# A change to a kernel

A Trainium2 kernel in Tile for eight cores. Each change is traced through the code before it is run; then its result is given, and at the end why.

## The inputs

From the reference program:

~~~python
D_MODEL = 1024
BATCH = 1
SEQ = 512
DEPTH = 2
N_MEM = 256
CONV_CH = D_MODEL // 2
CONV_WIDTH = 31
DIFF_HEADS = 4
DIFF_HEAD_DIM = 64
DIFF_V_DIM = 2 * DIFF_HEAD_DIM
DIFF_QK = DIFF_HEADS * 2 * DIFF_HEAD_DIM
DIFF_WIDTH = DIFF_HEADS * DIFF_V_DIM
IN_COLS = 2 * CONV_CH + 2 * DIFF_QK + DIFF_WIDTH
Q_BLOCK = 128
REL_BUCKETS = 32
REL_MAX_DIST = 128
RWKV_HEAD_DIM = 64
RWKV_HEADS = D_MODEL // RWKV_HEAD_DIM
DECAY_LORA = 64
ICLR_LORA = 64
GATE_LORA = 160
GN_EPS = 64e-5
XATTN_HEADS = 4
XATTN_HEAD_DIM = D_MODEL // XATTN_HEADS
FFN_HIDDEN = 4 * D_MODEL
N_EVEN = (DEPTH + 1) // 2
N_ODD = DEPTH // 2
NORM_EPS = 1e-6
kernel_name = 'hybrid_conv_diffattn_rwkv7_encoder'
~~~

## The kernel

This version passes the check below. Parts that the changes do not touch are left out, as marked.

~~~python
import math
from contextlib import ExitStack
import numpy as np
import concourse.bass as bass
from concourse import mybir
from concourse.kernels.custom_comms import mesh
ALL = ("core_a", "core_b", "hbm")
HEAD = ("core_a", "core_b")
RG = [list(range(8))]
BF = mybir.dt.bfloat16
F16 = mybir.dt.float16
F32 = mybir.dt.float32
ACT = mybir.ActivationFunctionType
OP = mybir.AluOpType
AX = mybir.AxisListType
DBG = None
H3X = False
def input_shard_spec():
    return {
        "rel_bias_table": (None, HEAD),
        "conv_w": (None, None, ALL),
        "conv_b": (None, ALL),
        "rwkv_w_r": (None, None, ALL),
# ... lines 24 to 33 stand in the diff
        "rwkv_k_a": (None, ALL),
        "rwkv_r_k": (None, ALL, None),
        "rwkv_ln_g": (None, ALL),
        "rwkv_ln_b": (None, ALL),
        **({"h3x": (None, None, None, ALL)} if H3X else {}),
        "ffn_w_up": (None, None, ALL),
        "ffn_w_down": (None, ALL, None),
    }
def _buckets():
    rel = np.arange(-511, 512)
    n = np.abs(rel)
    nf = np.maximum(n, 1).astype(np.float32)
    large = 8 + (np.log(nf / np.float32(8)) / np.float32(math.log(16.0)) * np.float32(8)).astype(np.int32)
    large = np.minimum(large, 15)
    b = np.where(rel > 0, 16, 0) + np.where(n < 8, n, large)
    oh = np.zeros((32, 1024), np.float32)
    oh[b, np.arange(1023)] = 1.0
    return oh
def kernel(tc, ins, outs):
    nc = tc.nc
    V, S, G, T, SP = nc.vector, nc.scalar, nc.gpsimd, nc.tensor, nc.sync
    CH = 32
    RS = 1.0 / 16
    NCH = 512 // CH
    oh_d = nc.inline_tensor(_buckets(), name="relpos_onehot")
# ... lines 59 to 66 stand in the diff
    def dbg(name, ap):
        if DBG is None:
            return
        d = nc.dram_tensor("dbg_" + name, list(ap.shape), ap.dtype)
        SP.dma_start(out=d[:], in_=ap)
        DBG.append("dbg_" + name)
    def after(dma, inst):
        if inst is not None:
            tc.add_manual_dep(
                dma.ins,
                inst.ins.name,
                mybir.DependencyInfo(mybir.DependencyClass.Sync, mybir.DependencyReason.DATA),
                reason="pace weight load",
            )
    with (
        tc.sbuf_pool(name="const", bufs=1) as cp,
        tc.sbuf_pool(name="wt", bufs=1) as wp,
# ... lines 84 to 86 left out
    ):
        st = ExitStack()
        l0 = st.enter_context(tc.sbuf_pool(name="l0", bufs=1))
        S.preload_act_table_set("natural_log_exp_and_others")
        pid = SP.partition_id()
        def ps(dtype=F32, name="mm"):
            return pp.tile([128, 512 if dtype == F32 else 1024], dtype, name=name, tag="mm")
        xf = wp.tile([128, 4, 1024], BF, name="xf", tag="u8", bufs=3)
        xv = ins["x"][0].rearrange("(t p) d -> p t d", p=128)
        for t in range(4):
            (SP if t % 2 == 0 else S).dma_start(out=xf[:, t, :], in_=xv[:, t, :])
        bank = cp.tile([128, 128], BF, name="bank")
        V.memset(bank[:], 0.0)
        SP.dma_start(out=bank[0:16, :], in_=ins["norm_mix"].rearrange("l (k p) -> (l k) p", p=128))
        SP.dma_start(out=bank[16:32, :], in_=ins["norm_xattn"].rearrange("l (k p) -> (l k) p", p=128))
        SP.dma_start(out=bank[32:48, :], in_=ins["norm_mem"].rearrange("l (k p) -> (l k) p", p=128))
        SP.dma_start(out=bank[48:64, :], in_=ins["norm_ffn"].rearrange("l (k p) -> (l k) p", p=128))
        SP.dma_start(out=bank[64:72, :], in_=ins["norm_final"].rearrange("(k p) -> k p", p=128))
        SP.dma_start(out=bank[72:120, :], in_=ins["rwkv_mu"].rearrange("o m (k p) -> (o m k) p", p=128))
        win = l0.tile([128, 8, 6, 64], BF, name="win", tag="win")
        w_in = ins["ab_w_in"][0]
        for g in range(4):
            SP.dma_start(
                out=win[:, :, g, :],
                in_=w_in[:, 0:2048].rearrange("(k p) (g c) -> p k g c", p=128, g=4)[:, :, g, bass.ds(pid * 64, 64)],
            )
        xt = l0.tile([64, 1024], BF, name="xt", tag="t2", bufs=2)
        SP.dma_start(out=xt[:], in_=ins["x"][0, bass.ds(pid * 64, 64), :])
        SP.dma_start(
            out=win[:, :, 4:6, :].rearrange("p k a c -> p k (a c)"),
            in_=w_in[:, 2048:2560].rearrange("(k p) (h c) -> p k h c", p=128, c=128)[:, :, bass.ds(pid // 2, 1), :],
        )
        bank2 = cp.tile([128, 128], BF, name="bank2")
        V.memset(bank2[:], 0.0)
        S.dma_start(out=bank2[0:2, :], in_=ins["rwkv_w0"][0])
        S.dma_start(out=bank2[2:4, :], in_=ins["rwkv_a0"][0])
        S.dma_start(out=bank2[4:5, :], in_=ins["rwkv_k_k"][:])
        S.dma_start(out=bank2[5:6, :], in_=ins["rwkv_k_a"][:])
        S.dma_start(out=bank2[6:7, :], in_=ins["rwkv_r_k"].rearrange("o h n -> o (h n)"))
        S.dma_start(out=bank2[7:8, :], in_=ins["rwkv_ln_g"][:])
        S.dma_start(out=bank2[8:9, :], in_=ins["rwkv_ln_b"][:])
        S.dma_start(out=bank2[9:10, :], in_=ins["diff_subln_g"][:])
        cw = ins["conv_w"][0]
        S.dma_start(out=bank2[10:25, :].rearrange("j (two c) -> j two c", two=2), in_=cw[0:30, :].rearrange("(j two) c -> j two c", two=2))
        S.dma_start(out=bank2[25:26, 0:64], in_=cw[30:31, :])
        S.dma_start(out=bank2[26:34, 0:64], in_=ins["conv_ln_g"].rearrange("o (r c) -> (o r) c", c=64))
        S.dma_start(out=bank2[34:42, 0:64], in_=ins["conv_ln_b"].rearrange("o (r c) -> (o r) c", c=64))
        S.dma_start(out=bank2[42:43, 0:64], in_=ins["conv_b"][:])
        S.dma_start(out=bank2[43:44, 0:64], in_=ins["diff_lq1"][:])
        S.dma_start(out=bank2[43:44, 64:128], in_=ins["diff_lq2"][:])
        S.dma_start(out=bank2[44:45, 0:64], in_=ins["diff_lk1"][:])
        S.dma_start(out=bank2[44:45, 64:128], in_=ins["diff_lk2"][:])
        ident = cp.tile([128, 128], BF, name="ident")
        G.memset(ident[:], 1.0)
        G.affine_select(out=ident[:], in_=ident[:], pattern=[[-1, 128]], compare_op=OP.is_equal, fill=0.0, base=0, channel_multiplier=1)
        identh = cp.tile([128, 128], F16, name="identh")
        V.tensor_copy(identh[:], ident[:])
        i64 = cp.tile([128, 128], F16, name="i64")
        V.tensor_scalar(out=i64[:], in0=ident[:], scalar1=64.0, scalar2=None, op0=OP.mult)
        flip = cp.tile([128, 128], BF, name="flip")
        G.memset(flip[:], 1.0)
        G.affine_select(out=flip[:], in_=flip[:], pattern=[[1, 128]], compare_op=OP.is_equal, fill=0.0, base=-127, channel_multiplier=1)
        ohs = l0.tile([32, 1024], BF, name="ohs", tag="t2", bufs=2)
        G.dma_start(out=ohs[:], in_=oh_d[:])
        masks = cp.tile([128, 4, 128], BF, name="masks")
        G.dma_start(out=masks[:], in_=msk_d.rearrange("p (m c) -> p m c", m=4))
        ones = cp.tile([128, 128], BF, name="ones")
        V.memset(ones[:], 1.0)
        bones = cp.tile([128, 128], BF, name="bones")
        V.memset(bones[:], 0.0)
        V.memset(bones[0:64, 0:64], 1.0)
# ... lines 158 to 165 stand in the diff
        V.memset(cst[:, 0:1], 1e-6)
        V.memset(cst[:, 1:2], 1e-5)
        V.memset(cst[:, 2:3], 64e-5 * RS * RS)
        eps6, eps5, epsg = cst[:, 0:1], cst[:, 1:2], cst[:, 2:3]
        gv = cp.tile([128, 128], F32, name="gv")
        gv2 = cp.tile([128, 64], F32, name="gv2")
        t0 = ps(BF)
        T.transpose(t0[:, 0:128], bank[:], ident[:])
        V.tensor_copy(gv[:], t0[:, 0:128])
        t0 = ps(BF)
        T.transpose(t0[:, 0:128], bank2[:], ident[:])
        V.tensor_copy(gv2[:], t0[:, 0:64])
        def rms(h, goff, name, split=False):
            sq = tp.tile([128, 8, 64], BF, name="sq")
            S.activation(sq[:], h[:], ACT.Square)
            hg = tp.tile([128, 8, 64], F32, name="hg")
            V.tensor_tensor(out=hg[:], in0=h[:], in1=gv[:, goff : goff + 8].unsqueeze(2).to_broadcast([128, 8, 64]), op=OP.mult)
# ... lines 183 to 186 left out
            S.activation(rs[:], ss[:, 0:64], ACT.Ln, scale=1.0 / 1024, bias=eps6)
            S.activation(rs[:], rs[:], ACT.Exp, scale=-0.5)
            hn = tp.tile([128, 8, 64], F16, name="hn")
            rb_ = rs[:].unsqueeze(1).to_broadcast([128, 8, 64])
# ... lines 191 to 195 left out
        def split_hl(f):
            hi = tp.tile([128, 8, 64], F16, name="hi")
            S.copy(hi[:], f[:])
            lo = tp.tile([128, 8, 64], F16, name="lo")
            V.tensor_tensor(out=lo[:], in0=f[:], in1=hi[:], op=OP.subtract)
            return hi, lo
        def gather_h(hn, name):
            hall = ap_.tile([128, 8, 512], F16, name="hall", tag="hall")
            mesh.tile_mesh_allgather_device(tc, hall[:], hn[:].rearrange("p k t -> p (k t)"), "R p f -> S p R f", replica_groups=RG)
            return hall[:].rearrange("p r (k t) -> p r k t", k=8)
        def load_big(src, name, inst):
            w = wp.tile([128, 8, 1024], BF, name=name, tag="wbig", bufs=3)
            sv = src.rearrange("(k p) c -> p k c", p=128)
            for q in range(2):
                after(SP.dma_start(out=w[:, 4 * q : 4 * q + 4, :], in_=sv[:, 4 * q : 4 * q + 4, :]), inst)
            return w
        def big(w, *acts):
            o = ps()
            n = 8 * len(acts)
            for d in range(8):
                for i, (a, k) in enumerate((a, k) for a in acts for k in range(8)):
                    T.matmul(o[:, d * 64 : d * 64 + 64], w[:, k, d * 128 : d * 128 + 128], a[:, k, :], start=(i == 0), stop=(i == n - 1))
            return o
        XT = wp.tile([128, 8, 512], BF, name="XT", tag="u8", bufs=3)
        for t in range(4):
            t0 = ps(BF)
            for k in range(8):
                T.transpose(t0[:, k * 128 : k * 128 + 128], xf[:, t, k * 128 : k * 128 + 128], ident[:])
            (S.copy if t % 2 else V.tensor_copy)(XT[:, :, t * 128 : t * 128 + 128], t0[:].rearrange("p (k t) -> p k t", k=8))
        xsq = wp.tile([128, 8, 512], BF, name="xsq", tag="u8", bufs=3)
        for k in range(8):
            if k % 2:
                S.activation(xsq[:, k, :], XT[:, k, :], ACT.Square)
            else:
                V.tensor_tensor(out=xsq[:, k, :], in0=XT[:, k, :], in1=XT[:, k, :], op=OP.mult)
        t0 = ps()
# ... lines 232 to 234 left out
        S.activation(R0[:], t0[:], ACT.Ln, scale=1.0 / 1024, bias=eps6)
        S.activation(R0[:], R0[:], ACT.Exp, scale=-0.5)
        hres = ap_.tile([128, 8, 64], F32, name="hres", tag="hres", bufs=2)
        t0 = ps(BF)
        for k in range(8):
            T.transpose(t0[:, k * 64 : k * 64 + 64], xt[:, k * 128 : k * 128 + 128], ident[0:64, 0:64])
# ... lines 241 to 261 left out
        S.dma_start(out=tabT[:], in_=ins["rel_bias_table"][:])
# ... lines 263 to 267 left out
        S.dma_start(out=fdram[:], in_=fsb[:])
        strip = l0.tile([128, 896], BF, name="strip")
        fap = bass.AP(fdram, 0, [[1, 128], [1, 896]])
        S.dma_start(out=strip[:], in_=fap)
# ... lines 272 to 274 left out
        V.tensor_tensor(out=lp[0:64, 0:1], in0=gv2[0:64, 43:44], in1=gv2[0:64, 44:45], op=OP.mult)
        V.tensor_tensor(out=lp[64:128, 1:2], in0=gv2[64:128, 43:44], in1=gv2[64:128, 44:45], op=OP.mult)
        t0 = ps()
# ... lines 278 to 281 left out
        V.tensor_tensor(out=nlam[:], in0=le[:, 1:2], in1=le[:, 0:1], op=OP.subtract)
        V.tensor_scalar(out=nlam[:], in0=nlam[:], scalar1=-lam_init, scalar2=None, op0=OP.add)
        subg = cp.tile([128, 1], F32, name="subg")
        V.tensor_scalar(out=subg[:], in0=gv2[:, 9:10], scalar1=1.0 - lam_init, scalar2=None, op0=OP.mult)
# ... lines 286 to 294 left out
        V.tensor_tensor(out=ug[:], in0=pu[:], in1=R0[:], op=OP.mult)
        sg = l0.tile([64, 512], F32, name="sg", tag="f2", bufs=3)
        S.activation(sg[:], ug[64:128, :], ACT.Exp, scale=-1.0)
        V.tensor_scalar(out=sg[:], in0=sg[:], scalar1=1e18, scalar2=None, op0=OP.min)
# ... lines 299 to 302 left out
        V.tensor_tensor(out=up[0:64, 15:527], in0=ug[0:64, :], in1=sg[:], op=OP.mult)
        V.tensor_tensor(out=up[64:128, 14:526], in0=ug[0:64, :], in1=sg[:], op=OP.mult)
# ... lines 305 to 307 left out
        V.scalar_tensor_tensor(out=qT[:], in0=pqk[0:64, :], scalar=0.125, in1=R0[0:64, :], op0=OP.mult, op1=OP.mult)
        last0 = V.tensor_tensor(out=kT[:], in0=pqk[64:128, :], in1=R0[64:128, :], op=OP.mult)
# ... lines 310 to 318 left out
        V.tensor_tensor(out=vf[:], in0=pv[:], in1=R0[:], op=OP.mult)
        t0 = ps(F16)
# ... lines 321 to 353 left out
        t0 = ps()
# ... lines 355 to 357 left out
        V.tensor_scalar(out=cmu[:], in0=t0[0:64, 0:64], scalar1=-1.0 / 512, scalar2=None, op0=OP.mult)
        xc = l0.tile([64, 8, 64], F32, name="xc", tag="f2", bufs=3)
        V.tensor_tensor(out=xc[:], in0=crx[:], in1=cmu[:].unsqueeze(1).to_broadcast([64, 8, 64]), op=OP.add)
        xq = l0.tile([64, 8, 64], BF, name="xq", bufs=1)
        S.activation(xq[:], xc[:], ACT.Square)
        t0 = ps()
# ... lines 364 to 368 left out
        V.tensor_tensor(out=xc[:], in0=xc[:], in1=crs[:].unsqueeze(1).to_broadcast([64, 8, 64]), op=OP.mult)
        V.tensor_tensor(out=xc[:], in0=xc[:], in1=gv2[0:64, 26:34].unsqueeze(2).to_broadcast([64, 8, 64]), op=OP.mult)
        V.tensor_tensor(out=xc[:], in0=xc[:], in1=gv2[0:64, 34:42].unsqueeze(2).to_broadcast([64, 8, 64]), op=OP.add)
        xs = l0.tile([64, 8, 64], F32, name="xs", tag="f2", bufs=3)
        S.activation(xs[:], xc[:], ACT.Exp, scale=-1.0)
        V.tensor_scalar(out=xs[:], in0=xs[:], scalar1=1e18, scalar2=None, op0=OP.min)
# ... lines 375 to 384 left out
        after(SP.dma_start(out=memt[:], in_=ins["mem"][0].rearrange("(j p) d -> p j d", p=128)), last0)
# ... lines 386 to 437 left out
        V.scalar_tensor_tensor(out=dv[:], in0=ov[:, :, 1, :], scalar=nlam[:], in1=ov[:, :, 0, :], op0=OP.mult, op1=OP.add)
        dq = l0.tile([128, 256], BF, name="dq", bufs=1)
        S.activation(dq[:], dv[:].rearrange("p h t -> p (h t)"), ACT.Square)
        t0 = ps()
# ... lines 442 to 462 left out
        def xattn(l, h, wq, wo):
            hi, lo = rms(h, 16 + 8 * l, f"xn{l}", split=True)
# ... lines 465 to 481 left out
            for s in range(2):
                S.activation(p_[:, 256 * s : 256 * s + 256], s_[:, 256 * s : 256 * s + 256], ACT.Exp, bias=mx[:, s : s + 1], accum_out=sm[:, s : s + 1])
# ... lines 484 to 486 left out
            for s in range(2):
                V.tensor_scalar(out=p_[:, 256 * s : 256 * s + 256], in0=p_[:, 256 * s : 256 * s + 256], scalar1=sm[:, s : s + 1], scalar2=None, op0=OP.mult)
                for j in range(2):
                    T.transpose(tt[:, (2 * s + j) * 128 : (2 * s + j) * 128 + 128], p_[:, 256 * s + 128 * j : 256 * s + 128 * j + 128], identh[:])
# ... lines 491 to 504 left out
            S.copy(ox[:].rearrange("p k t -> p (k t)"), po[:])
            return residual(big(wo, ox), h)
        def ffn(l, h):
            hn = rms(h, 48 + 8 * l, f"fn{l}")
            HN = gather_h(hn, f"agf{l}")
# ... lines 510 to 513 left out
            for m in range(4):
                o = ps()
                for k in range(8):
                    T.matmul(o[:], wup[l][:, k, m * 128 : m * 128 + 128], HN[:, :, k, :], start=(k == 0), stop=(k == 7))
                rl = fp.tile([128, 512], F32, name="rl", bufs=2)
                S.activation(rl[:], o[:], ACT.Relu, scale=0.125)
                V.tensor_tensor(out=hid[:, m, :], in0=rl[:], in1=rl[:], op=OP.mult)
            fs = fp.tile([128, 8, 8, 64], F16, name="fs")
            for d in range(8):
# ... lines 523 to 525 left out
                ev = S.copy if d % 2 else V.tensor_copy
                first = ev(fs[:, :, d, :], o[:].rearrange("p (s t) -> p s t", s=8))
            fr = fp.tile([128, 8, 512], F16, name="fr")
            mesh.tile_mesh_alltoall_device(tc, fr[:], fs[:].rearrange("p s d t -> p s (d t)"), replica_groups=RG)
# ... lines 530 to 543 left out
        if "h3x" in ins:
# ... lines 545 to 547 left out
            for q in range(3):
                SP.dma_start(out=h3b[:], in_=ins["h3x"][q])
                if q == 0:
                    V.tensor_copy(h3[:], h3b[:])
                else:
                    V.tensor_tensor(out=h3[:], in0=h3[:], in1=h3b[:], op=OP.add)
        wr_ = ins["rwkv_w_r"][0], ins["rwkv_w_k"][0], ins["rwkv_w_v"][0]
        wraw = wp.tile([128, 8, 484], BF, name="wraw", tag="u8", bufs=3)
# ... lines 556 to 582 stand in the diff
        sr = ExitStack()
# ... lines 584 to 651 stand in the diff
        G.memset(smask[:], 1.0)
        G.memset(smask[:, 0, :].rearrange("p (c t) -> p c t", t=CH)[:, :, 0:1], 0.0)
        G.memset(smask[:, 1, :].rearrange("p (c t) -> p c t", t=CH)[:, :, CH - 1 : CH], 0.0)
        hal2 = ap_.tile([128, 8, 512], F16, name="hall", tag="hall")
        AR = hal2[:, 0:4, :].rearrange("p (z r) (q a t) -> p z (r q) a t", z=2, q=2, a=2)
        Bf = rp_.tile([128, 2, 512], F16, name="Bf")
        Kf = rp_.tile([128, 2, 512], F16, name="Kf")
        kd = rp_.tile([128, 2, 512], F16, name="kd")
        wtot = rp_.tile([128, 2, NCH], F32, name="wtot")
        Btok = hal2[:, 4:6, :].rearrange("p z (q t) -> p z q t", q=4)
# ... lines 662 to 670 stand in the diff
            V.tensor_scalar(out=L[:], in0=L[:], scalar1=dc, scalar2=dc, op0=OP.mult, op1=OP.add)
            A = rp_.tile([128, 512], F32, name="A", tag="f512", bufs=5)
            S.activation(A[:], pa[:], ACT.Tanh, scale=0.5, bias=nw0[:, 2 + z : 3 + z])
            V.tensor_scalar(out=A[:], in0=A[:], scalar1=0.5, scalar2=0.5, op0=OP.mult, op1=OP.add)
            c = rp_.tile([128, 512], F32, name="c", tag="f512", bufs=5)
            if z == 0:
                V.tensor_tensor_scan(out=c[:], data0=smask[:, 0, :], data1=L[:], initial=0.0, op0=OP.mult, op1=OP.add)
            else:
                V.tensor_tensor_scan(out=c[:, ::-1], data0=smask[:, 1, ::-1], data1=L[:, ::-1], initial=0.0, op0=OP.mult, op1=OP.add)
            cmid = rp_.tile([128, NCH], F32, name="cmid", tag="cmid", bufs=2)
            cv = c[:].rearrange("p (n t) -> p n t", t=CH)
# ... lines 682 to 688 stand in the diff
            S.activation(Ep[:], c[:], ACT.Exp)
            En = rp_.tile([128, 512], F16, name="En", tag="b512", bufs=5)
            S.activation(En[:], c[:], ACT.Exp, scale=-1.0)
            e = CH - 1 if z == 0 else 0
            wt_ = rp_.tile([128, NCH], F32, name="wt_", tag="wt_", bufs=2)
            V.tensor_copy(wt_[:], cv[:, :, e : e + 1].rearrange("p n t -> p (n t)"))
            if z == 0:
                V.tensor_tensor(out=wt_[:, 0 : NCH - 1], in0=wt_[:, 0 : NCH - 1], in1=cmid[:, 1:NCH], op=OP.add)
# ... lines 697 to 709 stand in the diff
                T.transpose(t0[:, t * 128 : t * 128 + 128], Bf[:, z, t * 128 : t * 128 + 128], identh[:])
                T.transpose(t0[:, 512 + t * 128 : 640 + t * 128], Kf[:, z, t * 128 : t * 128 + 128], identh[:])
            S.copy(Btok[:, z].rearrange("p t c -> p (t c)"), t0[:, 0:512])
# ... lines 713 to 792 stand in the diff
        Pb = rp_.tile([128, 2, NCH, 64], F16, name="Pb")
        for z in range(2):
            pq = ps()
            for h in range(2):
                hs = slice(h * 64, h * 64 + 64)
# ... lines 798 to 807 stand in the diff
            for rg in range(4):
                o = ps()
                for h in range(2):
                    hs = slice(h * 64, h * 64 + 64)
                    rs_ = slice(rg * 32, rg * 32 + 32)
                    for z in range(2):
                        for t in range(4):
                            col = (z * 4 + t) * 64
                            pr_ = prods(z, h, t, rs_, hs)
                            for i_, (l_, r_) in enumerate(pr_):
                                T.matmul(o[hs, col : col + 64], l_, r_, start=(i_ == 0), stop=(i_ == len(pr_) - 1), tile_position=(rg * 32, h * 64))
                banks.append(o[:].rearrange("p (z t j) -> p z t j", z=2, t=4))
            return banks
        for rg, o in enumerate(chunk_mm("P", lambda z, h, t, rs_, hs: [(RB[z, h][rs_, t, 0:64], Btok[rs_, z, t, hs])])):
            V.tensor_tensor(
                out=Pb[:].rearrange("p z (t r) j -> p z t r j", r=4)[:, :, :, rg, :],
                in0=o,
# ... lines 825 to 832 stand in the diff
            V.tensor_tensor(
                out=Zw[:].rearrange("p z (t r) j -> p z t r j", r=4)[:, :, :, rg, :],
                in0=o,
                in1=wtot[:].rearrange("p z (t r) -> p z t r", r=4)[:, :, :, rg].unsqueeze(3).to_broadcast([128, 2, 4, 64]),
                op=OP.mult,
            )
        for i in range(NCH):
            for z in range(2):
                cn = i if z == 0 else NCH - 1 - i
                nx = cn + 1 if z == 0 else cn - 1
                if i == 0:
                    V.tensor_copy(Sb[:, z, nx, :], Zw[:, z, cn, :])
                    continue
                if i < NCH - 1:
                    pst = ps()
                    for h in range(2):
                        hs = slice(h * 64, h * 64 + 64)
                        T.matmul(pst[hs, 0:64], Pb[hs, z, cn, :], Sb[hs, z, cn, :], start=True, stop=True)
                    V.scalar_tensor_tensor(
                        out=Sb[:, z, nx, :], in0=pst[:, 0:64], scalar=wtot[:, z, cn : cn + 1], in1=Zw[:, z, cn, :], op0=OP.mult, op1=OP.add
                    )
                for h in range(2):
                    hs = slice(h * 64, h * 64 + 64)
                    T.matmul(py[hs, cn * CH : cn * CH + CH], Sb[hs, z, cn, :], Qb[hs, z, cn * CH : cn * CH + CH], start=False, stop=False)
# ... lines 857 to 877 stand in the diff
        yrx = rp_.tile([128, 8, 64], F16, name="yrx")
        mesh.tile_mesh_alltoall_device(tc, yrx[:], ysend[:], replica_groups=RG)
        h4 = residual(big(w_o, yrx), h3)
        sr.close()
        dbg("h4", h4[:])
        h5 = xattn(1, h4, wq1, wo1)
        dbg("h5", h5[:])
        h6, _ = ffn(1, h5)
        dbg("h6", h6[:])
        hn = rms(h6, 64, "fin")
        t0 = ps(F16)
        for k in range(8):
            T.transpose(t0[0:64, k * 128 : k * 128 + 128], hn[:, k, :], identh[:])
        fo = ap_.tile([64, 1024], BF, name="fo")
        V.tensor_copy(fo[:], t0[0:64, :])
        fin = wp.tile([64, 8, 1024], BF, name="fin", tag="wbig", bufs=3)
        mesh.tile_mesh_allgather_device(tc, fin[:], fo[:], "R p f -> S p R f", replica_groups=RG)
        SP.dma_start(out=outs[0].rearrange("o (r p) f -> p (o r) f", p=64), in_=fin[:])
~~~

## The check

Each version is built for the chip and then run in the instruction-level simulator with its race detector on. The run must end, and the outputs must be finite and agree with the reference within bounds. A version can fail by a data race, a semaphore race, a deadlock, NaN or inf, wrong values, a read of memory that it has not written, or a refusal by the build. The simulator fills memory that was never written with NaN and refuses most reads of bytes that still belong to an earlier tile. Tile gives a tile its slot at its first write; tiles of one tag take their slots in the order in which the code first writes them, while other ready work may be reordered; a deadlock over slots is found when the kernel is built. The race detector takes semaphore waits and drains, with what follows from them, as order. Queue order serves between TensorE's matmuls and transposes, except in the row-tile case below; on another engine it does not order a compute instruction's write after an earlier compute instruction's read, whatever the distance. It also counts as data races, when nothing orders them, two engines on one PSUM bank and 32-partition quadrant, reads included; two matmuls from different row tiles of one tiling mode into one bank and quadrant; and two Pool instructions in which different Q7 cores both read or both write the same 16 partitions, the cores being counted from each operand's start partition. A wait on an engine's compute instruction covers its earlier compute instructions. Most reads of SBUF or PSUM bytes last written under another tensor's name are refused, padding included.

## Change 1, to the kernel above

~~~diff
--- before.py
+++ after.py
@@ -24,10 +24,8 @@
         "rwkv_w_k": (None, None, ALL),
         "rwkv_w_v": (None, None, ALL),
         "rwkv_w0": (None, None, ALL),
-        "rwkv_w1": (None, None, None, ALL),
         "rwkv_w2": (None, None, None, ALL),
         "rwkv_a0": (None, None, ALL),
-        "rwkv_a1": (None, None, None, ALL),
         "rwkv_a2": (None, None, None, ALL),
         "rwkv_g2": (None, None, ALL),
         "rwkv_k_k": (None, ALL),
@@ -59,8 +57,8 @@
     r_, c_ = np.arange(128)[:, None], np.arange(128)[None, :]
     same = (r_ // CH) == (c_ // CH)
     msk = np.concatenate(
-        [same & (r_ < c_), same & (r_ <= c_), same & (r_ > c_), same & (r_ >= c_)], axis=1
-    ).astype(np.float32)
+        [m.astype(np.float32) * s for m, s in ((same & (r_ < c_), -1), (same & (r_ <= c_), 1), (same & (r_ > c_), -1), (same & (r_ >= c_), 1))], axis=1
+    )
     msk_d = nc.inline_tensor(msk, name="chunk_masks")
     fdram = nc.dram_tensor("relvec", [1, 1024], BF)
     dbgn = []
@@ -158,8 +156,10 @@
         V.memset(bones[64:128, 64:128], 1.0)
         zero = cp.tile([128, 128], BF, name="zero")
         V.memset(zero[:], 0.0)
-        hident = cp.tile([128, 128], BF, name="hident")
-        V.tensor_scalar(out=hident[:], in0=ident[:], scalar1=0.5, scalar2=None, op0=OP.mult)
+        nidh = cp.tile([128, 128], F16, name="nidh")
+        V.tensor_scalar(out=nidh[:], in0=ident[:], scalar1=-1.0, scalar2=None, op0=OP.mult)
+        cent = cp.tile([128, 128], F16, name="cent")
+        V.scalar_tensor_tensor(out=cent[:], in0=bones[:], scalar=-1.0 / 64, in1=ident[:], op0=OP.mult, op1=OP.add)
         ident2 = cp.tile([128, 64], BF, name="ident2")
         V.tensor_tensor(out=ident2[:], in0=ident[:, 0:64], in1=ident[:, 64:128], op=OP.add)
         cst = cp.tile([128, 8], F32, name="cst")
@@ -556,27 +556,31 @@
         G.memset(wraw[:, :, 384:484], 0.0)
         for i in range(3):
             after(SP.dma_start(out=wraw[:, :, i * 128 : i * 128 + 128], in_=wr_[i].rearrange("(k p) c -> p k c", p=128)), last0)
-        for z in range(2):
-            after(SP.dma_start(out=wraw[:, :, 384 + 8 * z : 392 + 8 * z], in_=ins["rwkv_w1"][0, z].rearrange("(k p) c -> p k c", p=128)), last0)
-            after(SP.dma_start(out=wraw[:, :, 416 + 8 * z : 424 + 8 * z], in_=ins["rwkv_a1"][0, z].rearrange("(k p) c -> p k c", p=128)), last0)
+        for i, nm in enumerate(("rwkv_w1", "rwkv_a1")):
+            src = ins[nm][0].rearrange("z (k p) c -> p z k c", p=128)[:, bass.ds(pid // 4, 1), :, bass.ds((pid % 4) * 16, 16)]
+            after(SP.dma_start(out=wraw[:, :, 384 + 32 * i : 400 + 32 * i].unsqueeze(1), in_=src), last0)
         g1v = ins["rwkv_g1"][0].rearrange("(k p) c -> p k c", p=128)
         after(SP.dma_start(out=wraw[:, :, 448:464], in_=g1v[:, :, bass.ds(pid * 16, 16)]), last0)
         after(SP.dma_start(out=wraw[:, :, 480:484], in_=g1v[:, :, bass.ds(pid * 4 + 128, 4)]), last0)
         wB = wp.tile([128, 8, 484], F16, name="wB", tag="u8", bufs=3)
         wA = wp.tile([128, 8, 484], F16, name="wA", tag="u8", bufs=3)
-        for lo, hi, mi in ((0, 128, 0), (128, 256, 2), (256, 384, 3), (384, 416, 1), (416, 448, 4), (448, 484, 5)):
-            mu = gv[:, 72 + 8 * mi : 80 + 8 * mi].unsqueeze(2).to_broadcast([128, 8, hi - lo])
-            G.tensor_tensor(out=wB[:, :, lo:hi], in0=wraw[:, :, lo:hi], in1=mu, op=OP.mult)
-            G.tensor_tensor(out=wA[:, :, lo:hi], in0=wraw[:, :, lo:hi], in1=wB[:, :, lo:hi], op=OP.subtract)
-        lw2 = wp.tile([128, 2, 2, 128], BF, name="lw2")
-        G.memset(lw2[:], 0.0)
+        muh = cp.tile([128, 48], F32, name="muh")
+        muc = cp.tile([128, 48], F32, name="muc")
+        G.tensor_scalar(out=muh[:], in0=gv[:, 72:120], scalar1=0.5, scalar2=None, op0=OP.mult)
+        G.tensor_scalar(out=muc[:], in0=gv[:, 72:120], scalar1=-1.0, scalar2=1.0, op0=OP.mult, op1=OP.add)
+        for lo, hi, mi in ((128, 256, 2), (384, 416, 1), (416, 448, 4), (448, 484, 5), (0, 128, 0), (256, 384, 3)):
+            for w_, m_, e_ in ((wB, muh, V), (wA, muc, G)):
+                e_.tensor_tensor(
+                    out=w_[:, :, lo:hi], in0=wraw[:, :, lo:hi], in1=m_[:, 8 * mi : 8 * mi + 8].unsqueeze(2).to_broadcast([128, 8, hi - lo]), op=OP.mult
+                )
+        lw2 = wp.tile([128, 2, 128], BF, name="lw2")
         lg2 = wp.tile([128, 2, 128], BF, name="lg2")
-        for z in range(2):
-            for i, nm in enumerate(("rwkv_w2", "rwkv_a2")):
-                for r in range(8):
-                    after(SP.dma_start(out=lw2[r * 16 + z * 8 : r * 16 + z * 8 + 8, i, z, :], in_=ins[nm][0, z, r * 8 : r * 8 + 8, :]), last0)
+        G.memset(lg2[:, 1, :], 0.0)
+        for i, nm in enumerate(("rwkv_w2", "rwkv_a2")):
+            after(SP.dma_start(out=lw2[:, i, :], in_=ins[nm][0].rearrange("z r c -> (z r) c")), last0)
         after(SP.dma_start(out=lg2[:, 0, :], in_=ins["rwkv_g2"][0, 0:128, :]), last0)
-        after(SP.dma_start(out=lg2[0:32, 1, :], in_=ins["rwkv_g2"][0, 128:160, :]), last0)
+        for r in range(8):
+            after(SP.dma_start(out=lg2[16 * r : 16 * r + 4, 1, :], in_=ins["rwkv_g2"][0, 128 + 4 * r : 132 + 4 * r, :]), last0)
         w_o = load_big(ins["rwkv_w_o"][0], "w_o", last1)
         wq1 = load_big(ins["xattn_w_q"][1], "wq1", last1)
         wo1 = load_big(ins["xattn_w_o"][1], "wo1", last1)
@@ -584,68 +588,67 @@
         rp_ = sr.enter_context(tc.sbuf_pool(name="rw", bufs=1))
         hn = rms(h3, 8, "rn")
         HN = gather_h(hn, "agr")
-        def shifted(lo, m, i):
-            p1 = ps()
-            for k in range(8):
-                T.matmul(p1[0:m, :], wB[:, k, lo : lo + m], HN[:, :, k, :], start=(k == 0), stop=(k == 7))
-            sb = rp_.tile([128, 514], F16, name="shb")
-            G.memset(sb[:, 0:1], 0.0)
-            G.memset(sb[:, 513:514], 0.0)
-            S.copy(sb[0:m, 1:513], p1[0:m, :])
-            p0 = ps()
-            for k in range(8):
-                T.matmul(p0[0:m, :], wA[:, k, lo : lo + m], HN[:, :, k, :], start=(k == 0), stop=False)
-            T.matmul(p0[0:m, :], hident[0:m, 0:m], sb[0:m, 0:512], start=False, stop=False)
-            T.matmul(p0[0:m, :], hident[0:m, 0:m], sb[0:m, 2:514], start=False, stop=True)
-            return p0
-        kp = shifted(128, 128, 2)
+        hs = wp.tile([128, 8, 8, 64], F16, name="hs", tag="u8", bufs=3)
+        V.tensor_tensor(out=hs[:, 1:8, :, 0:1], in0=HN[:, 0:7, :, 63:64], in1=HN[:, 1:8, :, 1:2], op=OP.add)
+        V.tensor_copy(hs[:, 0, :, 0:1], HN[:, 0, :, 1:2])
+        V.tensor_tensor(out=hs[:, 0:7, :, 63:64], in0=HN[:, 0:7, :, 62:63], in1=HN[:, 1:8, :, 0:1], op=OP.add)
+        V.tensor_copy(hs[:, 7, :, 63:64], HN[:, 7, :, 62:63])
+        for k in range(8):
+            V.tensor_tensor(out=hs[:, :, k, 1:63], in0=HN[:, :, k, 0:62], in1=HN[:, :, k, 2:64], op=OP.add)
+        def shifted(lo, m):
+            o = ps()
+            for k in range(8):
+                T.matmul(o[0:m, :], wA[:, k, lo : lo + m], HN[:, :, k, :], start=(k == 0), stop=False)
+            for k in range(8):
+                T.matmul(o[0:m, :], wB[:, k, lo : lo + m], hs[:, :, k, :], start=False, stop=(k == 7))
+            return o
+        kp = shifted(128, 128)
+        kq = rp_.tile([128, 512], F16, name="kq", tag="b512", bufs=5)
+        S.activation(kq[:], kp[:], ACT.Square, scale=gv2[:, 4:5])
         kT_ = rp_.tile([128, 512], F16, name="kT_")
-        V.tensor_copy(kT_[:], kp[:])
+        S.copy(kT_[:], kp[:])
         kk = rp_.tile([128, 512], F32, name="kk", tag="f512", bufs=5)
         V.tensor_scalar(out=kk[:], in0=kp[:], scalar1=gv2[:, 4:5], scalar2=None, op0=OP.mult)
-        kq = rp_.tile([128, 512], F16, name="kq", tag="b512", bufs=5)
-        S.activation(kq[:], kk[:], ACT.Square)
+        pl = shifted(384, 100)
         t0 = ps()
         T.matmul(t0[:], bones[:], kq[:], start=True, stop=True)
         kr = rp_.tile([128, 512], F32, name="kr", tag="f512", bufs=5)
         V.tensor_scalar(out=kr[:], in0=t0[:], scalar1=1e-24, scalar2=None, op0=OP.max)
         S.activation(kr[:], kr[:], ACT.Ln)
-        S.activation(kr[:], kr[:], ACT.Exp, scale=-0.5)
+        kr_i = S.activation(kr[:], kr[:], ACT.Exp, scale=-0.5)
         kkn = rp_.tile([128, 512], F16, name="kkn")
         V.tensor_tensor(out=kkn[:], in0=kk[:], in1=kr[:], op=OP.mult)
-        nkk = rp_.tile([128, 512], F16, name="nkk")
-        V.tensor_scalar(out=nkk[:], in0=kkn[:], scalar1=-1.0, scalar2=None, op0=OP.mult)
         lsc = cp.tile([128, 1], F32, name="lsc")
-        V.memset(lsc[:], 0.5)
-        V.memset(lsc[0:32, :], 1.0)
-        pl = shifted(384, 100, 0)
+        G.memset(lsc[:], 0.5)
+        G.memset(lsc[0:32, :], 1.0)
         lsg = rp_.tile([128, 512], F32, name="lsg", tag="f512", bufs=5)
-        S.preload_act_table_set("exp_and_others")
-        S.activation(lsg[0:100, :], pl[0:100, :], ACT.Tanh, scale=lsc[0:100, :])
-        lor = [rp_.tile([16, 512], F16, name=f"lor{i}", tag="b512", bufs=5) for i in range(4)]
-        V.tensor_copy(lor[0][:], lsg[0:16, :])
-        V.tensor_copy(lor[1][:], pl[32:48, :])
-        V.tensor_scalar(out=lor[2][:], in0=lsg[64:80, :], scalar1=0.5, scalar2=0.5, op0=OP.mult, op1=OP.add)
-        V.tensor_scalar(out=lor[3][0:4, :], in0=lsg[96:100, :], scalar1=0.5, scalar2=0.5, op0=OP.mult, op1=OP.add)
-        lrx = rp_.tile([128, 4, 512], F16, name="lrx")
-        for i in range(4):
-            n = 16 if i < 3 else 4
-            mesh.tile_mesh_allgather_device(tc, lrx[0 : 8 * n, i, :], lor[i][0:n, :], "R p f -> S (R p) f", replica_groups=RG)
-        rp = shifted(0, 128, 1)
-        rT = rp_.tile([128, 512], F16, name="rT")
-        V.tensor_copy(rT[:], rp[:])
+        ld = S.preload_act_table_set("exp_and_others")
+        after(ld, kr_i)
+        tn = S.activation(lsg[0:100, :], pl[0:100, :], ACT.Tanh, scale=lsc[0:100, :])
+        after(tn, ld)
+        lor = rp_.tile([16, 4, 512], F16, name="lor", tag="a4")
+        G.memset(lor[:, 3, :], 0.0)
+        V.tensor_copy(lor[:, 1, :], pl[32:48, :])
+        V.tensor_copy(lor[:, 0, :], lsg[0:16, :])
+        V.tensor_scalar(out=lor[:, 2, :], in0=lsg[64:80, :], scalar1=0.5, scalar2=0.5, op0=OP.mult, op1=OP.add)
+        V.tensor_scalar(out=lor[0:4, 3, :], in0=lsg[96:100, :], scalar1=0.5, scalar2=0.5, op0=OP.mult, op1=OP.add)
+        lrx = rp_.tile([128, 4, 512], F16, name="lrx", tag="b4")
+        mesh.tile_mesh_allgather_device(tc, lrx[:].rearrange("p i f -> p (i f)"), lor[:].rearrange("p i f -> p (i f)"), "R p f -> S (R p) f", replica_groups=RG)
+        rp = shifted(0, 128)
         rS = rp_.tile([128, 512], F16, name="rS")
-        V.tensor_scalar(out=rS[:], in0=rT[:], scalar1=RS, scalar2=None, op0=OP.mult)
-        vp = shifted(256, 128, 3)
+        S.activation(rS[:], rp[:], ACT.Copy, scale=RS)
+        vp = shifted(256, 128)
         vT = rp_.tile([128, 512], F16, name="vT")
-        V.tensor_copy(vT[:], vp[:])
+        S.copy(vT[:], vp[:])
         t0 = ps(F16)
         for t in range(4):
             T.transpose(t0[:, t * 128 : t * 128 + 128], vT[:, t * 128 : t * 128 + 128], identh[:])
         vtok = rp_.tile([128, 4, 128], F16, name="vtok")
-        V.tensor_scalar(out=vtok[:].rearrange("p t c -> p (t c)"), in0=t0[:, 0:512], scalar1=1.0 / RS, scalar2=None, op0=OP.mult)
+        S.activation(vtok[:].rearrange("p t c -> p (t c)"), t0[:, 0:512], ACT.Copy, scale=1.0 / RS)
         nw0 = cp.tile([128, 4], F32, name="nw0")
         V.tensor_scalar(out=nw0[:], in0=gv2[:, 0:4], scalar1=0.5, scalar2=None, op0=OP.mult)
+        rk16 = cp.tile([128, 1], F32, name="rk16")
+        V.tensor_scalar(out=rk16[:], in0=gv2[:, 6:7], scalar1=1.0 / RS, scalar2=None, op0=OP.mult)
         oka = cp.tile([128, 1], F32, name="oka")
         V.tensor_scalar(out=oka[:], in0=gv2[:, 5:6], scalar1=-1.0, scalar2=1.0, op0=OP.mult, op1=OP.add)
         smask = rp_.tile([128, 2, 512], F16, name="smask")
@@ -662,9 +665,9 @@
         Ktok = hal2[:, 6:8, :].rearrange("p z (q t) -> p z q t", q=4)
         for z in range(2):
             pw = ps()
-            T.matmul(pw[:], lw2[:, 0, z, :], lrx[:, 0, :], start=True, stop=True)
+            T.matmul(pw[:], lw2[64 * z : 64 * z + 64, 0, :], lrx[64 * z : 64 * z + 64, 0, :], start=True, stop=True)
             pa = ps()
-            T.matmul(pa[:], lw2[:, 1, z, :], lrx[:, 1, :], start=True, stop=True)
+            T.matmul(pa[:], lw2[64 * z : 64 * z + 64, 1, :], lrx[64 * z : 64 * z + 64, 1, :], start=True, stop=True)
             L = rp_.tile([128, 512], F32, name="L", tag="f512", bufs=5)
             S.activation(L[:], pw[:], ACT.Tanh, scale=0.5, bias=nw0[:, z : z + 1])
             dc = -0.5 * math.exp(-0.5)
@@ -682,7 +685,7 @@
             V.tensor_copy(cmid[:], cv[:, :, CH // 2 : CH // 2 + 1].rearrange("p n t -> p (n t)"))
             V.tensor_tensor(out=cv, in0=cv, in1=cmid[:].unsqueeze(2).to_broadcast([128, NCH, CH]), op=OP.subtract)
             cm = rp_.tile([128, 512], F32, name="cm", tag="f512", bufs=5)
-            V.tensor_tensor(out=cm[:], in0=c[:], in1=L[:], op=OP.subtract)
+            G.tensor_tensor(out=cm[:], in0=c[:], in1=L[:], op=OP.subtract)
             Em = rp_.tile([128, 512], F16, name="Em", tag="b512", bufs=5)
             S.activation(Em[:], cm[:], ACT.Exp)
             Ep = rp_.tile([128, 512], F16, name="Ep", tag="b512", bufs=5)
@@ -697,13 +700,14 @@
             else:
                 V.tensor_tensor(out=wt_[:, 1:NCH], in0=wt_[:, 1:NCH], in1=cmid[:, 0 : NCH - 1], op=OP.add)
             S.activation(wtot[:, z, :], wt_[:], ACT.Exp)
-            V.tensor_tensor(out=AR[:, z, :, 0, :], in0=nkk[:].rearrange("p (q t) -> p q t", q=4), in1=Em[:].rearrange("p (q t) -> p q t", q=4), op=OP.mult)
+            V.tensor_tensor(out=AR[:, z, :, 0, :], in0=kkn[:].rearrange("p (q t) -> p q t", q=4), in1=Em[:].rearrange("p (q t) -> p q t", q=4), op=OP.mult)
             V.tensor_tensor(out=AR[:, z, :, 1, :], in0=rS[:].rearrange("p (q t) -> p q t", q=4), in1=Ep[:].rearrange("p (q t) -> p q t", q=4), op=OP.mult)
             bz = rp_.tile([128, 512], F16, name="bz", tag="b512", bufs=5)
-            V.tensor_tensor(out=bz[:], in0=kkn[:], in1=A[:], op=OP.mult)
+            G.tensor_tensor(out=bz[:], in0=kkn[:], in1=A[:], op=OP.mult)
             V.tensor_tensor(out=Bf[:, z, :], in0=bz[:], in1=En[:], op=OP.mult)
-            V.tensor_scalar(out=A[:], in0=A[:], scalar1=gv2[:, 5:6], scalar2=oka[:], op0=OP.mult, op1=OP.add)
-            V.tensor_tensor(out=kd[:, z, :], in0=kT_[:], in1=A[:], op=OP.mult)
+            A2 = rp_.tile([128, 512], F32, name="A2", tag="f512", bufs=5)
+            V.tensor_scalar(out=A2[:], in0=A[:], scalar1=gv2[:, 5:6], scalar2=oka[:], op0=OP.mult, op1=OP.add)
+            G.tensor_tensor(out=kd[:, z, :], in0=kT_[:], in1=A2[:], op=OP.mult)
             V.scalar_tensor_tensor(out=Kf[:, z, :], in0=kd[:, z, :], scalar=RS, in1=En[:], op0=OP.mult, op1=OP.mult)
             t0 = ps(F16)
             for t in range(4):
@@ -713,80 +717,82 @@
             V.tensor_copy(Ktok[:, z].rearrange("p t c -> p (t c)"), t0[:, 512:1024])
         pg = ps()
         T.matmul(pg[:], lg2[:, 0, :], lrx[:, 2, :], start=True, stop=False)
-        T.matmul(pg[:], lg2[0:32, 1, :], lrx[0:32, 3, :], start=False, stop=True)
+        T.matmul(pg[:], lg2[:, 1, :], lrx[:, 3, :], start=False, stop=True)
         gt = rp_.tile([128, 512], F16, name="gt")
         S.copy(gt[:], pg[:])
         bo = rp_.tile([128, 512], F16, name="bo", tag="b512", bufs=5)
         ks = rp_.tile([128, 512], F32, name="ks", tag="f512", bufs=5)
         G.tensor_tensor(out=ks[:], in0=kd[:, 0, :], in1=kd[:, 1, :], op=OP.add)
-        V.scalar_tensor_tensor(out=bo[:], in0=rT[:], scalar=gv2[:, 6:7], in1=ks[:], op0=OP.mult, op1=OP.mult)
+        V.scalar_tensor_tensor(out=bo[:], in0=rS[:], scalar=rk16[:], in1=ks[:], op0=OP.mult, op1=OP.mult)
         t0 = ps()
         T.matmul(t0[:], bones[:], bo[:], start=True, stop=True)
         bon = rp_.tile([128, 512], F16, name="bon")
         V.tensor_tensor(out=bon[:], in0=t0[:], in1=vT[:], op=OP.mult)
-        GM, RB = {}, {}
-        for z in range(2):
-            for h in range(2):
-                hs = slice(h * 64, h * 64 + 64)
-                if h == 0:
-                    gmz = wp.tile([128, 2, 4, 3, 128], F16, name="gmz", tag="u8", bufs=3)
-                gm = gmz[:, h]
-                mt1 = rp_.tile([128, 4, 128], F16, name="mt1", tag="mt1", bufs=2)
-                m1 = rp_.tile([128, 4, 128], F16, name="m1", tag="m1", bufs=2)
-                pm = ps()
+        GM, RB, MP, MT = {}, {}, {}, {}
+        groups = [(z, h) for z in range(2) for h in range(2)]
+        for z, h in groups:
+            hs_ = slice(h * 64, h * 64 + 64)
+            if h == 0:
+                gmz = wp.tile([128, 2, 4, 4, 128], F16, name="gmz", tag="u8", bufs=3)
+            gm = gmz[:, h]
+            m1 = rp_.tile([128, 4, 128], F16, name="m1", tag="nm", bufs=8)
+            pm = ps()
+            for t in range(4):
+                tsl = slice(t * 128, t * 128 + 128)
+                pg_ = ps()
+                T.matmul(pg_[:, 0:256], Bf[hs_, z, tsl], AR[hs_, z, t].rearrange("p a t -> p (a t)"), start=True, stop=True)
+                T.matmul(pg_[:, 256:512], Kf[hs_, z, tsl], AR[hs_, z, t].rearrange("p a t -> p (a t)"), start=True, stop=True)
+                T.matmul(pm[:, tsl], AR[hs_, z, t, 0, :], Bf[hs_, z, tsl], start=True, stop=True)
+                mk = masks[:, 2 * z : 2 * z + 2, :].unsqueeze(1).to_broadcast([128, 2, 2, 128])
+                ov_ = gm[:, t].rearrange("p (m a) c -> p m a c", m=2)
+                if t < 3:
+                    V.tensor_tensor(out=ov_, in0=pg_[:].rearrange("p (m a c) -> p m a c", m=2, a=2), in1=mk, op=OP.mult)
+                else:
+                    gr = rp_.tile([128, 512], F32, name="gr", tag="f512", bufs=5)
+                    S.copy(gr[:], pg_[:])
+                    G.tensor_tensor(out=ov_, in0=gr[:].rearrange("p (m a c) -> p m a c", m=2, a=2), in1=mk, op=OP.mult)
+            gr = rp_.tile([128, 512], F32, name="gr", tag="f512", bufs=5)
+            S.copy(gr[:], pm[:])
+            G.tensor_tensor(out=m1[:], in0=gr[:].rearrange("p (t c) -> p t c", t=4), in1=masks[:, 2 - 2 * z, :].unsqueeze(1).to_broadcast([128, 4, 128]), op=OP.mult)
+            GM[z, h] = gm
+            MT[z, h] = [gm[:, t, 0, :] for t in range(4)]
+            MP[z, h] = [m1[:, t, :] for t in range(4)]
+        for z, h in groups:
+            hs_ = slice(h * 64, h * 64 + 64)
+            pr = ps()
+            for t in range(4):
+                T.matmul(pr[:, t * 128 : t * 128 + 64], AR[hs_, z, t, 0, :], nidh[hs_, hs_], start=True, stop=True)
+                T.matmul(pr[:, t * 128 + 64 : t * 128 + 128], GM[z, h][:, t, 2, :], vtok[:, t, hs_], start=True, stop=True)
+            rb = rp_.tile([128, 4, 128], F16, name="rb", tag="rb", bufs=8)
+            S.copy(rb[:].rearrange("p t c -> p (t c)"), pr[:])
+            RB[z, h] = rb
+        lev = int(math.log2(CH))
+        for li in range(lev):
+            for z, h in groups:
+                MTp, Mp, rb = MT[z, h], MP[z, h], RB[z, h]
+                if li < lev - 1:
+                    pt_ = ps()
+                    for t in range(4):
+                        T.matmul(pt_[:, t * 128 : t * 128 + 128], Mp[t], MTp[t], start=True, stop=True)
+                    nmt = rp_.tile([128, 4, 128], F16, name="nmt", tag="nmt", bufs=8)
+                    V.tensor_copy(nmt[:].rearrange("p t c -> p (t c)"), pt_[:])
+                    MT[z, h] = [nmt[:, t, :] for t in range(4)]
+                    if li < lev - 2:
+                        pm_ = ps()
+                        for t in range(4):
+                            T.matmul(pm_[:, t * 128 : t * 128 + 128], MTp[t], Mp[t], start=True, stop=True)
+                        nm = rp_.tile([128, 4, 128], F16, name="nm", tag="nm", bufs=8)
+                        (V.tensor_copy if h else S.copy)(nm[:].rearrange("p t c -> p (t c)"), pm_[:])
+                        MP[z, h] = [nm[:, t, :] for t in range(4)]
+                pr = ps()
+                T.matmul(pr[:], identh[:], rb[:].rearrange("p t c -> p (t c)"), start=True, stop=False)
                 for t in range(4):
-                    tsl = slice(t * 128, t * 128 + 128)
-                    pg_ = ps()
-                    T.matmul(pg_[:, 0:256], Bf[hs, z, tsl], AR[hs, z, t].rearrange("p a t -> p (a t)"), start=True, stop=True)
-                    T.matmul(pg_[:, 256:512], Kf[hs, z, tsl], AR[hs, z, t].rearrange("p a t -> p (a t)"), start=True, stop=True)
-                    T.matmul(pm[:, tsl], AR[hs, z, t, 0, :], Bf[hs, z, tsl], start=True, stop=True)
-                    V.tensor_tensor(out=mt1[:, t, :], in0=pg_[:, 0:128], in1=masks[:, 2 * z, :], op=OP.mult)
-                    V.tensor_tensor(out=gm[:, t, 0, :], in0=pg_[:, 128:256], in1=masks[:, 2 * z + 1, :], op=OP.mult)
-                    V.tensor_tensor(
-                        out=gm[:, t, 1:3, :],
-                        in0=pg_[:, 256:512].rearrange("p (m c) -> p m c", m=2),
-                        in1=masks[:, 2 * z : 2 * z + 2, :],
-                        op=OP.mult,
-                    )
-                V.tensor_tensor(
-                    out=m1[:],
-                    in0=pm[:].rearrange("p (t c) -> p t c", t=4),
-                    in1=masks[:, 2 - 2 * z, :].unsqueeze(1).to_broadcast([128, 4, 128]),
-                    op=OP.mult,
-                )
-                GM[z, h] = gm
-                pr = ps()
-                for t in range(4):
-                    T.matmul(pr[:, t * 128 : t * 128 + 64], AR[hs, z, t, 0, :], identh[hs, hs], start=True, stop=True)
-                    T.matmul(pr[:, t * 128 + 64 : t * 128 + 128], gm[:, t, 1, :], vtok[:, t, hs], start=True, stop=True)
-                MTp = [mt1[:, t, :] for t in range(4)]
-                Mp = [m1[:, t, :] for t in range(4)]
-                rb = rp_.tile([128, 4, 128], F16, name="rb", tag="rb", bufs=6)
-                S.copy(rb[:].rearrange("p t c -> p (t c)"), pr[:])
-                lev = int(math.log2(CH))
-                for li in range(lev):
-                    pr = ps()
-                    T.matmul(pr[:], identh[:], rb[:].rearrange("p t c -> p (t c)"), start=True, stop=False)
-                    for t in range(4):
-                        T.matmul(pr[:, t * 128 : t * 128 + 128], MTp[t], rb[:, t, :], start=False, stop=(t == 3))
-                    nrb = rp_.tile([128, 4, 128], F16, name="rb", tag="rb", bufs=6)
-                    if li < lev - 1:
-                        pt_ = ps()
-                        for t in range(4):
-                            T.matmul(pt_[:, t * 128 : t * 128 + 128], Mp[t], MTp[t], start=True, stop=True)
-                        nmt = rp_.tile([128, 4, 128], F16, name="nmt", tag="nmt", bufs=2)
-                        V.tensor_copy(nmt[:].rearrange("p t c -> p (t c)"), pt_[:])
-                        if li < lev - 2:
-                            pm_ = ps()
-                            for t in range(4):
-                                T.matmul(pm_[:, t * 128 : t * 128 + 128], MTp[t], Mp[t], start=True, stop=True)
-                            nm = rp_.tile([128, 4, 128], F16, name="nm", tag="nm", bufs=2)
-                            S.copy(nm[:].rearrange("p t c -> p (t c)"), pm_[:])
-                            Mp = [nm[:, t, :] for t in range(4)]
-                        MTp = [nmt[:, t, :] for t in range(4)]
-                    S.copy(nrb[:].rearrange("p t c -> p (t c)"), pr[:])
-                    rb = nrb
-                RB[z, h] = rb
+                    T.matmul(pr[:, t * 128 : t * 128 + 128], MTp[t], rb[:, t, :], start=False, stop=(t == 3))
+                nrb = rp_.tile([128, 4, 128], F16, name="rb", tag="rb", bufs=8)
+                last_rb = S.copy(nrb[:].rearrange("p t c -> p (t c)"), pr[:])
+                RB[z, h] = nrb
+        ld = S.preload_act_table_set("natural_log_exp_and_others")
+        after(ld, last_rb)
         py = pp.tile([128, 512], F32, name="py", tag="mm")
         T.matmul(py[:], zero[:], vT[:], start=True, stop=False)
         Qb = rp_.tile([128, 2, 512], F16, name="Qb")
@@ -798,10 +804,10 @@
                 gm, rb = GM[z, h], RB[z, h]
                 for t in range(4):
                     tsl = slice(t * 128, t * 128 + 128)
-                    T.matmul(pq[hs, tsl], rb[:, t, 0:64], gm[:, t, 0, :], start=True, stop=False)
+                    T.matmul(pq[hs, tsl], rb[:, t, 0:64], gm[:, t, 1, :], start=True, stop=False)
                     T.matmul(pq[hs, tsl], identh[hs, hs], AR[hs, z, t, 1, :], start=False, stop=True)
-                    T.matmul(py[hs, tsl], rb[:, t, 64:128], gm[:, t, 0, :], start=False, stop=False)
-                    T.matmul(py[hs, tsl], vtok[:, t, hs], gm[:, t, 2, :], start=False, stop=False)
+                    T.matmul(py[hs, tsl], rb[:, t, 64:128], gm[:, t, 1, :], start=False, stop=False)
+                    T.matmul(py[hs, tsl], vtok[:, t, hs], gm[:, t, 3, :], start=False, stop=False)
             S.copy(Qb[:, z, :], pq[:])
         def chunk_mm(name, prods):
             banks = []
@@ -825,8 +831,8 @@
                 in1=ident2[:].unsqueeze(1).unsqueeze(1).to_broadcast([128, 2, 4, 64]),
                 op=OP.add,
             )
-        Sb = rp_.tile([128, 2, NCH, 64], F16, name="Sb")
-        Zw = rp_.tile([128, 2, NCH, 64], F16, name="Zw")
+        Sb = rp_.tile([128, 2, NCH, 64], F16, name="Sb", tag="b4")
+        Zw = rp_.tile([128, 2, NCH, 64], F16, name="Zw", tag="a4")
         for rg, o in enumerate(
             chunk_mm("Z", lambda z, h, t, rs_, hs: [(Btok[rs_, z, t, hs], RB[z, h][rs_, t, 64:128]), (Ktok[rs_, z, t, hs], vtok[rs_, t, hs])])
         ):
@@ -857,21 +863,17 @@
         T.matmul(py[:], zero[:], vT[:], start=False, stop=True)
         yb = rp_.tile([128, 512], F16, name="yb", tag="b512", bufs=5)
         S.copy(yb[:], py[:])
-        t0 = ps()
-        T.matmul(t0[:], bones[:], yb[:], start=True, stop=True)
-        ym = rp_.tile([128, 512], F32, name="ym", tag="f512", bufs=5)
-        S.activation(ym[:], t0[:], ACT.Copy, scale=-1.0 / 64)
-        yc = rp_.tile([128, 512], F32, name="yc", tag="f512", bufs=5)
-        V.tensor_tensor(out=yc[:], in0=py[:], in1=ym[:], op=OP.add)
+        pyc = ps()
+        T.matmul(pyc[:], cent[:], yb[:], start=True, stop=True)
         yq = rp_.tile([128, 512], F16, name="yq", tag="b512", bufs=5)
-        S.activation(yq[:], yc[:], ACT.Square)
+        S.activation(yq[:], pyc[:], ACT.Square)
         t0 = ps()
         T.matmul(t0[:], bones[:], yq[:], start=True, stop=True)
-        S.preload_act_table_set("natural_log_exp_and_others")
+        yc = rp_.tile([128, 512], F32, name="yc", tag="f512", bufs=5)
         yr = rp_.tile([128, 512], F32, name="yr", tag="f512", bufs=5)
         S.activation(yr[:], t0[:], ACT.Ln, scale=1.0 / 64, bias=epsg)
         S.activation(yr[:], yr[:], ACT.Exp, scale=-0.5)
-        V.scalar_tensor_tensor(out=yc[:], in0=yc[:], scalar=gv2[:, 7:8], in1=yr[:], op0=OP.mult, op1=OP.mult)
+        V.scalar_tensor_tensor(out=yc[:], in0=pyc[:], scalar=gv2[:, 7:8], in1=yr[:], op0=OP.mult, op1=OP.mult)
         V.scalar_tensor_tensor(out=yc[:], in0=yc[:], scalar=gv2[:, 8:9], in1=bon[:], op0=OP.add, op1=OP.add)
         ysend = rp_.tile([128, 8, 64], F16, name="ysend")
         V.tensor_tensor(out=ysend[:].rearrange("p s t -> p (s t)"), in0=yc[:], in1=gt[:], op=OP.mult)
~~~

### Trace

**1. Hunks in order.**
- Shard spec: `rwkv_w1` and `rwkv_a1` are no longer sharded.
- Masks: the strict ones become -1.
- Constants: `hident` goes; `nidh` and `cent` come.
- Weights: `wraw` columns 384:400 and 416:432 are filled by a `pid` slice; `muh` and `muc` are new; `wB` is made on V and `wA` on G; `lw2` is [128,2,128]; `lg2[:,1]` is zeroed and filled in rows 16r..16r+3.
- `hs` (tag `u8`) replaces `shb`; `shifted` becomes one PSUM group; one `lor`/`lrx` gather (tags `a4`, `b4`); table loads get manual edges.
- z loop: K=64 matmuls; `cm`, `bz`, `kd` move to G; `A2` is new.
- Chunk matrices: `gmz` gains a fourth plane; four groups run in step; tags `nm`, `nmt`, `rb` have 8 buffers.
- `Sb` takes tag `b4`, `Zw` takes `a4`. The tail centres y with `cent`.

**2. Shift algebra.** Formerly the value was (w-wμ)x + 0.5·wμ·(prev+next). Now `muh`=μ/2 and `muc`=1-μ, with `hs`=prev+next, which is the same. `gv[:, 72:120]` has 48 columns and `m_[:, 8*mi : 8*mi+8]` ends at 48 for mi=5. `hs` cells: t=0 of r=1..7 is HN[r-1,63]+HN[r,1]; r=0 takes HN[0,1]; t=63 of r=0..6 is HN[r,62]+HN[r+1,0]; r=7 takes HN[7,62]; t=1..62 takes HN[t-1]+HN[t+1]. Every cell is written before `shifted` reads it. The name `hs` is later rebound to a slice, but all four calls (128, 384, 0, 256) precede that, and the new loops use `hs_`.

**3. LoRA layout.** Core R loads z=R//4 and columns (R%4)*16..+15. Gathered row R*16+p equals 64z + (R%4)*16+p. `lw2` is `(z r)`, so row 64z+r: they match (R=0 gives 0..15, R=5 gives 80..95 with z=1 and r=16..31, R=7 gives 112..127). Gate: row 16R+p matches `g2[0:128]`. The extra four sit at rows 16R..16R+3, and `lg2[16*r:16*r+4,1]` holds g2 rows 128+4r. The other rows are zero on both sides through `G.memset(lor[:, 3, :], 0.0)` and the `lg2` memset, both issued before the partial overwrites and tracked by Tile. `lw2` is now fully written by two 128-row DMAs, so its missing memset leaves no hole.

**4. DMA legality.** Is the new source legal? Source [128,1,8,16] meets destination `wraw[...].unsqueeze(1)` [128,1,8,16]. The destination keeps partitions in dim 0, and 16 bf16 are contiguous. Offsets peak at z=1 and column 48+16=64, in bounds. `pid // 2` is in passing code; `%` and two dynamic dims in one pattern have no printed precedent, so a small builder uncertainty remains.

**5. Columns of `pl`.** Columns 400:416, 432:448 and 464:480 stay zero from `G.memset(wraw[:, :, 384:484], 0.0)`. Tanh reads `pl[0:100]`, all written by m=100. `lsg` is read at 0:16, 64:80 and 96:100, inside the written rows.

**6. Tag `u8`, 3 slots of 8192 B.** Order: `wraw`, `wB`, `wA`, `hs`, `gmz` z=0, `gmz` z=1. `hs` takes `wraw`'s slot once the wB/wA products are done. Both `gmz` tiles take slots that `wB`, `wA` or `hs` held, once `shifted(256,128)` has read them. `gmz` is 2·4·4·128·2 = 8192 B, as is `hs`. Every wait points to code that comes earlier.

**7. Tag `f512`, 5 slots.** kk, kr, lsg, L0, A0, c0, cm0, A20, L1, A1, c1, cm1, A21, ks, eight `gr`, then yr and yc by first write. kk and kr end at `kkn`, lsg at the `lor` copies, L0 at `cm`, A0 at `bz` and `A2`: all precede the reuse. Tag `b512`: kq, Em, Ep, En, bz per z, then bo, yb, yq; five back is always finished. No cycle.

**8. Tags `nm`, `nmt`, `rb`, 8 slots, lev=5.** `nm`: m1 ×4 in 0-3; li=0 fills 4-7; li=1 returns to 0-3, whose m1 was last read at li=0; li=2 takes 4-7, last read at li=1; li=3 only reads li=2's. `nmt`: li=0..3 alternate halves, and the half replaced at li=2 was last read at li=1. `rb`: initial, then li=0..4; li=1 replaces the initial four, read at li=0. The final four are li=4's and nothing follows. Locals `MTp, Mp, rb` are taken before MT and MP are replaced, so `pr` uses the old power.

**9. Tags `a4`, `b4`, one slot each.** `lor` ends at the gather, `Zw` begins long after. `lrx` ends at the `pg` matmuls, `Sb` begins at i=0 of the scan. `Sb[:,0,0]` and `Sb[:,1,15]` are never written; are they read? At i=0 the `continue` skips them, and i=1 reads z=0 cn=1 and z=1 cn=14, both written at i=0. `Pb` products likewise use cn from i≥1. `Zw` is filled for all rg before reading.

**10. Signs.** AR[a=0] is now +kkn·Em. Strict masks of -1 give gm planes 0 and 2 equal to the old mt1 and K·(-kk); planes 1 and 3 keep the +1 masks. `m1` uses masks index 2-2z: 2 for z=0, 0 for z=1, both strict and negative. The rb seed is AR·`nidh`, again the old value; its right half uses plane 2. Readers of planes 1 and 3 were renumbered in `pq` and `py`. `rS`·`rk16` = (r/16)(16·r_k), equal to the old product.

**11. Engine legality.** G operands: `cm`, `bz`, `kd`, `wA`, and masking from `gr` all lie in SBUF; PSUM goes first through `S.copy(gr...)`, as the Trainium skill's PSUM page requires by barring GpSimd from PSUM. All G accesses start at partition 0, so core k always meets its own 16 partitions, including `lsc` [0:128] then [0:32]. The tail's `yc` has one PSUM input. `pl` and `kp` are read by both S and V from one bank; Tile's bank tracker serializes these.

**12. Row tiles.** z=1 matmuls use rows 64:128 for `pw` and `pa`, each into its own tile with one matmul. A reused bank is released only after its reader, which is a wait. `pg` now has two K=128 matmuls. `pr` mixes K=64 and K=128 as before, only with `nidh` as operand. `cent` = ident - bones/64 is symmetric and exact in F16, so `pyc` is y minus its head mean; `py` has a closed group before `yb` reads it.

**13. Table loads.** `after(ld, kr_i)` needs `preload_act_table_set` to return an instruction, which no printed line proves. The edges run forward: kr_i → ld → tn, and last_rb → ld. Tanh on `L` needs `lrx`, hence `tn`, so it follows the load. No cycle.

**14. Space.** Added: nm 6144, nmt 6144, rb 2048 B and small constants. Removed: mt1 2048, m1 2048, shb 1028, nkk 1024, rT 1024 B, `lw2` 512 B, and separate `lrx` room of 4096 B; `lor` shares with `Zw`. Growth is near 3 KiB, and the total cannot be formed.

**15. Weighing.** No race, hole, cycle or sign fault was found. The riskiest new access is `Sb` in `lrx`'s slot; `T.matmul(pg[:], lg2[:, 1, :], lrx[:, 3, :]...)` ends the old tile, and the `i == 0` `continue` avoids unwritten chunks. Residual doubts are the builder's handling of `pid % 4`, the returned load and space. A pass is forecast.

Verdict before the run: it passes the check (chance of passing: 83 in 100).

### Result

The version passed the check.

## Why change 1 passed

A near version produced NaN or inf:

~~~text
concourse.bass_interp.WorkerFailure: Worker process crashed during simulation: 1 (exit code 1), 2 (exit code 1), 3 (exit code 1), 4 (exit code 1), 5 (exit code 1), 6 (exit code 1), 7 (exit code 1), 8 (exit code 1)
Worker 1 raised bass_rust.NonfiniteError: gmz_1602 has 5 nonfinite elements, 0.00762939453125%
(The other workers' errors are in this exception's `raised`, and on stderr.)
~~~

From that version to this one:

~~~diff
--- before.py
+++ after.py
@@ -749,8 +749,10 @@
                     V.tensor_tensor(out=ov_, in0=pg_[:].rearrange("p (m a c) -> p m a c", m=2, a=2), in1=mk, op=OP.mult)
                 else:
-                    S.copy(gm[:, t].rearrange("p m c -> p (m c)"), pg_[:])
-                    G.tensor_tensor(out=ov_, in0=ov_, in1=mk, op=OP.mult)
-            S.copy(m1[:].rearrange("p t c -> p (t c)"), pm[:])
-            G.tensor_tensor(out=m1[:], in0=m1[:], in1=masks[:, 2 - 2 * z, :].unsqueeze(1).to_broadcast([128, 4, 128]), op=OP.mult)
+                    gr = rp_.tile([128, 512], F32, name="gr", tag="f512", bufs=5)
+                    S.copy(gr[:], pg_[:])
+                    G.tensor_tensor(out=ov_, in0=gr[:].rearrange("p (m a c) -> p m a c", m=2, a=2), in1=mk, op=OP.mult)
+            gr = rp_.tile([128, 512], F32, name="gr", tag="f512", bufs=5)
+            S.copy(gr[:], pm[:])
+            G.tensor_tensor(out=m1[:], in0=gr[:].rearrange("p (t c) -> p t c", t=4), in1=masks[:, 2 - 2 * z, :].unsqueeze(1).to_broadcast([128, 4, 128]), op=OP.mult)
             GM[z, h] = gm
             MT[z, h] = [gm[:, t, 0, :] for t in range(4)]
~~~

The place that could most easily have broken is the Pool-side masking of the raw chunk products. Here `S.copy(gr[:], pg_[:])` writes an F32 tile, `G.tensor_tensor(out=ov_, in0=gr[:]...` multiplies by the mask, and only the masked product is rounded to F16 in `gmz`. The same holds for `m1` through its own `gr`.

The near version did `S.copy(gm[:, t]..., pg_[:])`, storing the unmasked product in F16 and masking afterwards. The message names `gmz_1602` with 5 nonfinite elements. The raw 128×128 product also holds the pairs that the mask drops: those from different 32-step chunks, and those on the wrong side of the diagonal within one chunk. `Bf`, `Kf` and `AR` carry exponentials centred per chunk by `cmid`, so such a pair can join two large factors. The F32 copy of the same product passes, so the nonfinite elements are values beyond the F16 range (65504). Multiplying by zero afterwards cannot repair an inf. 5 elements is 0.0076 % of 65536, the size of one [128, 512] write of `gm[:, t]`; the copy and the multiply after it both have that size.

The V branch (t < 3) multiplies straight from PSUM, so it never stores the raw value in F16.

The deciding fact, that the nonfinite elements of `gmz` fail the near version's run, comes from the message; the F16 and F32 types come from the code.

On a chip. No chip run of this version is shown, and a pass in the simulator leaves that open.

The trace in hindsight. The forecast was right, but the step that should have decided it is missing: step 11 treats `gr` only as the way out of PSUM ("PSUM goes first through `S.copy(gr...)`") and never asks about range before masking.

Step 14, "Growth is near 3 KiB", holds. It rightly omits `gmz`, which shares `u8`. Its list sums to 14336 B added against 11780 B removed, 2556 B; `nidh` and `cent` less `hident` add 256 B net, and `muh`, `muc` and `rk16` add 388 B, so about 3 KiB stands. 

The pass settles the doubts on `pid % 4`, the returned load instruction and space.

To carry over. When masking of a product of per-chunk exponentials moves from one PSUM-reading multiply to copy-then-mask, check that the intermediate's dtype holds the unmasked values, since a zero mask does not remove an inf.
